# Transformer layer: mLSTM and retention mixer, routed experts, gated embedding

A Trainium2 kernel in Tile, and a series of changes to it. Each change is traced through the code, then its result is given.

The kernel runs one layer over 1024 tokens of width 1024, with each large fp32 matmul split into three products of high and low parts in `mm3`. `Weights` streams weight units through a small ring of raw and split tiles, while side generators are advanced by `pump` between matmul blocks. `outproj` adds the projection to the residual in `hb`, computes router logits into `LG`, and stores the normalised rows in `z_dram`. `route` turns `LG` into gather and scatter indices, and each expert's rows are gathered into one of two `xg` tiles, the first two in `route`. `moe` transposes them, runs the expert and scatters to `Y_dram`. Tracked tile accesses and slot releases supply the waits between engines and DMAs, and `tail` combines `h_dram`, `Y_dram` and `e_dram`.

## The inputs

The reference program's inputs, by name, type and shape:

~~~text
x: float32 [1, 1024, 1024]
p: float32 [1, 1, 1024, 256]
positions: int32 [1, 1024]
attn_norm: float32 [1, 1024]
w_in: float32 [1, 1024, 4104]
conv_w: float32 [1, 4, 1024]
conv_b: float32 [1, 1024]
b_igate: float32 [1, 4]
b_fgate: float32 [1, 4]
ret_gn: float32 [1, 512]
ml_gn: float32 [1, 512]
w_out: float32 [1, 1024, 1024]
moe_norm: float32 [1, 1024]
w_group: float32 [1, 1024, 4]
b_group: float32 [1, 4]
w_router: float32 [1, 1024, 32]
b_router: float32 [1, 32]
w1: float32 [1, 32, 1024, 512]
w3: float32 [1, 32, 1024, 512]
w2: float32 [1, 32, 512, 1024]
w_ple_up: float32 [1, 256, 1024]
ple_norm: float32 [1, 1024]
ple_gate_norm: float32 [1, 1024]
w_ple_gate: float32 [1, 1024, 1024]
final_norm: float32 [1024]
~~~

## The kernel

This version passes the check below. Parts that the changes do not touch are left out, as marked.

~~~python
import math
from collections import deque
from contextlib import ExitStack
import numpy as np
import concourse.bass as bass
import concourse.tile as tile
from concourse import mybir
F32 = mybir.dt.float32
F32R = mybir.dt.float32r
BF = mybir.dt.bfloat16
I32 = mybir.dt.int32
AF = mybir.ActivationFunctionType
OP = mybir.AluOpType
AX = mybir.AxisListType
PSUM = bass.MemoryType.PSUM
DRAM = bass.MemoryType.DRAM
T = 1024
D = 1024
P = 128
NT = T // P
KD = D // P
RH, RD = 8, 64
MH, MD = 4, 128
CW = 4
NE = 32
NG = 4
EPG = 8
FE = 512
PLE = 256
EPS = 1e-6
ROPE_BASE = 10000.0
CONST = {}
def _const_pack():
    cols = []
    def put(name, a):
        a = np.asarray(a, np.float64).reshape(P, -1).astype(np.float32)
        o = sum(c.shape[1] for c in cols)
        CONST[name] = (o, o + a.shape[1])
        cols.append(a)
# ... lines 40 to 59 left out
_CONST_ARRAY = _const_pack()
class Weights:
    def __init__(self, nc, raw_tile, hl_tile):
        self.nc = nc
        self.raw_tile = raw_tile
        self.hl_tile = hl_tile
        self.units = []
        self.raw = {}
        self.hl = {}
        self.nf = 0
        self.ns = 0
        self.ahead = 3
    def add(self, *units):
        first = len(self.units)
        self.units.extend(units)
        return list(range(first, len(self.units)))
# ... lines 76 to 87 left out
    def split_to(self, n):
        while self.ns < min(n, len(self.units)):
            u = self.ns
            self.fetch_to(u + 1)
            _, kk, w = self.units[u]
            h, l = self.hl_tile(u)
            r = self.raw.pop(u)
            m = kk * w
            self.nc.scalar.activation(h[:, :m], r[:, :m], AF.Copy)
            self.nc.vector.tensor_tensor(l[:, :m], r[:, :m], h[:, :m].bitcast(F32), op=OP.subtract)
            self.hl[u] = (h[:, :m].rearrange("p (k n) -> p k n", k=kk),
                          l[:, :m].rearrange("p (k n) -> p k n", k=kk))
            self.ns += 1
            self.fetch_to(self.ns + self.ahead)
    def get(self, u, look=1):
        self.split_to(u + 1 + look)
        return self.hl[u]
def rows_of(ap, k0, kk, c0, c1):
    return ap[k0 * P:(k0 + kk) * P, c0:c1].rearrange("(k p) n -> p k n", p=P)
def bcast_rows(ap1d, n):
    return bass.AP(tensor=ap1d.tensor, offset=ap1d.offset, ap=[[0, P], [1, n]])
class Layer:
# ... lines 110 to 120 left out
    def pump(self, n=None):
        self.due += self.pace if n is None else n
        while self.due >= 1.0 and self.side:
            try:
                next(self.side[0])
                self.due -= 1.0
            except StopIteration:
                self.side.popleft()
        self.due = min(self.due, 1.0)
    def drain(self):
        while self.side:
            self.pump(1)
    def mark(self, label):
        self.marks.append((label, self.lastmm.ins.name))
    def mm3(self, out, lh, ll, rh, rl, first, last):
        mm = self.nc.tensor.matmul
        self.lastmm = mm(out, lh, rh, start=first, stop=False)
        mm(out, lh, rl, start=False, stop=False)
        mm(out, ll, rh, start=False, stop=last)
    def rstd(self, out, ss, n):
        g = self.nc.gpsimd
        g.tensor_scalar(out, ss, 1.0 / n, EPS, op0=OP.mult, op1=OP.add)
        g.tensor_tensor(out, out, self.neghalf[:, :out.shape[-1]], op=OP.pow)
    def split_pair(self, h, l, src):
        self.nc.scalar.activation(h, src, AF.Copy)
        self.nc.vector.tensor_tensor(l, src, h.bitcast(F32), op=OP.subtract)
    def build(self):
        tc, nc = self.tc, self.nc
        with ExitStack() as ctx:
            ctx.enter_context(tc.manual_schedule())
            self.cp = ctx.enter_context(tc.tile_pool(name="const", bufs=1))
            self.dp = ctx.enter_context(tc.tile_pool(name="dram", bufs=1, space=DRAM))
            self.ring = ctx.enter_context(tc.tile_pool(name="ring", bufs=1))
            self.psA = ctx.enter_context(tc.tile_pool(name="psA", bufs=4, space=PSUM))
            self.psB = ctx.enter_context(tc.tile_pool(name="psB", bufs=4, space=PSUM))
            self.xp = ctx.enter_context(tc.tile_pool(name="xp", bufs=2, side="right"))
# ... lines 157 to 161 left out
    def consts(self):
        nc, cp, i = self.nc, self.cp, self.i
        n = _CONST_ARRAY.shape[1]
        self.cst = cp.tile([P, n], F32, name="cst")
# ... lines 166 to 174 left out
        self.neghalf = cp.tile([P, 16], F32, name="neghalf")
        nc.vector.memset(self.neghalf, -0.5)
        self.gbc = cp.tile([P, D], F32, name="gbc")
    def mixer(self):
# ... lines 179 to 182 left out
        attR = ctxR.enter_context(tc.tile_pool(name="attR", bufs=1, side="right"))
        attM = ctxM.enter_context(tc.tile_pool(name="attM", bufs=1, side="right"))
        self.h_dram = self.dp.tile([T, D], F32, name="h_dram")
        self.y_dram = self.dp.tile([T, D], F32, name="y_dram")
        self.z_dram = self.dp.tile([T, D], F32, name="z_dram")
        self.e_dram = self.dp.tile([T, D], F32, name="e_dram")
        self.Y_dram = self.dp.tile([2 * T, D], F32, name="Y_dram")
        self.mg_dram = self.dp.tile([2, 16, P], F32, name="mg_dram")
        W = self.W = Weights(nc, lambda u: self.ring.tile([P, 2048], F32, name="raw", bufs=3),
                             lambda u: (self.ring.tile([P, 2048], F32R, name="wh", bufs=2),
                                        self.ring.tile([P, 2048], F32R, name="wl", bufs=2)))
        w_in = i["w_in"][0]
        def unit(k0, *cols):
            return ([rows_of(w_in, k0, 4, a, b) for a, b in cols], 4, sum(b - a for a, b in cols))
# ... lines 197 to 209 left out
        XH = self.XH = xp.tile([P, KD, 512], F32R, name="XH", bufs=1)
        XL = self.XL = xp.tile([P, KD, 512], F32R, name="XL", bufs=1)
        cur = {}
        def new_qk():
            cur["q"] = attM.tile([P, MH, 512], F32, name="qT", tag="qT")
            cur["k"] = attM.tile([P, MH, 512], F32, name="kT", tag="kT")
        def xslot(t):
            if t % 4 < 2:
                return xp.tile([P, D], F32, name="xt")
            return attM.tile([P, D], F32, name="x%d" % t, tag="qT" if t % 4 == 2 else "kT")
        self.xslot = xslot
        V = attM.tile([P, 4, MH, MD + 1], F32, name="V")
        MO = attM.tile([P, 4, 512], F32, name="MO")
        RV = attR.tile([P, 4, RH, RD], F32, name="RV")
        RG = attR.tile([P, 4, 512], F32, name="RG")
        gI = attM.tile([P, 4, MH], F32, name="gI")
        gF = attM.tile([P, 4, MH], F32, name="gF")
        carry = attM.tile([P, 8, 3], F32, name="carry")
        S = attM.tile([P, MH, MD + 1], F32, name="S")
        R = attR.tile([P, 4, P], F32, name="R")
        Mc = attM.tile([P, MH], F32, name="Mc")
        xt = {}
        def x_load(t):
            xt[t] = xslot(t)
            nc.sync.dma_start(xt[t], i["x"][0, t * P:(t + 1) * P, :])
        def x_norm(t):
            x = xt[t]
            sq = attR.tile([P, D], F32, name="sq", tag="sc")
            st = attR.tile([P, 2], F32, name="xst", bufs=2)
            nc.scalar.activation(sq, x, AF.Square, accum_out=st[:, 0:1])
            self.rstd(st[:, 1:2], st[:, 0:1], D)
            nc.vector.scalar_tensor_tensor(x, x, st[:, 1:2], self.gbc, op0=OP.mult, op1=OP.mult)
        def x_trans(t, src, dst=None):
            for b in range(2):
                p = psB.tile([P, 4, P], F32, name="pb")
                for k in range(4):
                    nc.tensor.transpose(p[:, k, :], src[:, (4 * b + k) * P:(4 * b + k + 1) * P], self.ident)
                s = slice((t % 4) * P, (t % 4) * P + P)
                self.split_pair(XH[:, 4 * b:4 * b + 4, s], XL[:, 4 * b:4 * b + 4, s], p)
# ... lines 249 to 262 left out
        RQ = attR.tile([P, 4, 512], F32, name="RQ")
        RK = attR.tile([P, 4, 512], F32, name="RK")
        gb = attM.tile([P, 8], F32, name="gb")
        nc.gpsimd.dma_start(gb[:, 0:4], bcast_rows(i["b_igate"][0], 4))
        nc.gpsimd.dma_start(gb[:, 4:8], bcast_rows(i["b_fgate"][0], 4))
        cv = [attR.tile([CW + 1, 512], F32, name="cv", tag=tg) for tg in ("qc", "kc")]
# ... lines 269 to 271 left out
        pos_i = attR.tile([P, NT], I32, name="pos_i")
        nc.gpsimd.dma_start(pos_i, i["positions"][0].rearrange("(t p) -> p t", p=P))
        cw = attM.tile([P, 8, CW + 1], F32, name="cw")
        def conv_taps():
            p = psB.tile([P, 8, CW + 1], F32, name="pb")
            for b in range(8):
                nc.tensor.transpose(p[:, b, :], cv[b // 4][:, (b % 4) * P:(b % 4 + 1) * P],
                                    self.ident[:CW + 1, :CW + 1])
            nc.vector.tensor_copy(cw, p)
            yield
# ... lines 282 to 285 left out
        C = attR.tile([P, NT, RD // 2], F32, name="C")
        Sn = attR.tile([P, NT, 2, RD // 2], F32, name="Sn")
        def rope_tables():
            n = NT * RD // 2
            ang = attR.tile([P, D], F32, name="ang", tag="sc")
            w = attM.tile([P, 512], F32, name="rpw", tag="kw")
            pf = attR.tile([P, NT], F32, name="pf")
# ... lines 293 to 324 left out
        def flush_conv():
            while pending:
                a = pending.pop()
                nc.scalar.activation(a, a, AF.Silu)
# ... lines 329 to 342 left out
        def rotary(t, n, ps, dst):
            x = ps.rearrange("p (h s f) -> p h s f", h=RH, s=2)
            d = dst[:, n, :].rearrange("p (h s f) -> p h s f", h=RH, s=2)
            b = attR.tile([P, RH, 2, RD // 2], F32, name="rb", bufs=1)
# ... lines 347 to 378 left out
        UT = attM.tile([P, 16], F32, name="UT")
        MP = attM.tile([P, 4, MH], F32, name="MP")
        EXA = attM.tile([P, 48], F32, name="EXA")
        EXB = attM.tile([P, 48], F32, name="EXB")
        def gates(half):
            f = gF.rearrange("p n h -> p (n h)")
            w = attM.tile([P, 16], F32, name="gw1")
            lf = attM.tile([P, 16], F32, name="glf")
# ... lines 387 to 391 left out
            pb = psB.tile([P, 4, P], F32, name="pb")
            nc.tensor.matmul(pb[:, 0, 0:16], self.causal, lf, start=True, stop=True)
            nc.tensor.matmul(pb[:, 1, 0:16], self.ones, lf, start=True, stop=True)
            b = attM.tile([P, 32], F32, name="gbl")
# ... lines 396 to 399 left out
            p2 = psB.tile([P, 4, P], F32, name="pb")
            nc.tensor.transpose(p2[:16, 0, :], UT, self.ident)
            u = attM.tile([16, P], F32, name="gu")
            nc.vector.tensor_copy(u, p2[:16, 0, :])
            cm = attM.tile([16, P], F32, name="gcm")
            nc.vector.tensor_tensor_scan(cm, u, u, -3.0e38, op0=OP.max, op1=OP.max)
            dg = attM.tile([16, 16], F32, name="gdg")
# ... lines 407 to 409 left out
            me = attM.tile([P, 16], F32, name="gme")
            for n in range(4):
# ... lines 412 to 414 left out
                mcur = MP[:, n + 1, :] if False else attM.tile([P, MH], F32, name="gmc", bufs=2)
# ... lines 416 to 418 left out
            dg2 = attM.tile([16, 16], F32, name="gdg2")
            mpc = attM.tile([16, 1], F32, name="gmpc")
            nc.vector.tensor_tensor(dg2, self.ident[:16, :16], mp[:16, :], op=OP.mult)
            nc.vector.tensor_reduce(mpc, dg2, axis=AX.X, op=OP.add)
            mg = attM.tile([16, P], F32, name="gmg")
# ... lines 424 to 435 left out
        def mg_load(half, n):
            m = mgbs[half, n] = attM.tile([P, MH, P], F32, name="mgb", bufs=2)
            nc.gpsimd.dma_start(m.rearrange("p h c -> p (h c)"), bcast_rows(self.mg_dram[half, n * 4], MH * P))
        def ml_chunk(half, n):
# ... lines 440 to 448 left out
            Ex = attM.tile([P, MH, P], F32, name="Ex")
# ... lines 450 to 460 left out
            pt = psB.tile([P, 4, P], F32, name="pb")
            for h in range(MH):
                nc.tensor.transpose(pt[:, h, :], kT[:, h, s], self.ident)
            psc = psB.tile([P, 4, P], F32, name="pb")
            for h in range(MH):
                nc.tensor.matmul(psc[:, h, :], kT[:, h, s], qT[:, h, s], start=True, stop=True)
            kw = attM.tile([P, MH, P], F32, name="kw", tag="kw")
# ... lines 468 to 470 left out
            pn = [psB.tile([P, 2, 256], F32, name="pb") for _ in range(2)]
# ... lines 472 to 477 left out
            if t + 1 < NT:
                pk = [psB.tile([P, 2, 256], F32, name="pb") for _ in range(2)]
# ... lines 480 to 485 left out
            hm = attM.tile([P, MH, P], F32, name="hm", bufs=2)
            st = attM.tile([P, 4, MH], F32, name="mst", bufs=2)
# ... lines 488 to 503 left out
        def ret_chunk(half, n):
            t = half * 4 + n
            qc = attR.tile([P, 4, P], F32, name="qc", tag="qc")
            kc = attR.tile([P, 4, P], F32, name="kc", tag="kc")
            for src, dst in ((RQ, qc), (RK, kc)):
                pt = psB.tile([P, 4, P], F32, name="pb")
# ... lines 510 to 513 left out
            sc = attR.tile([P, RH, P], F32, name="sc", tag="sc")
            ps = [psB.tile([P, 4, P], F32, name="pb") for _ in range(2)]
# ... lines 516 to 523 left out
            po = psB.tile([P, RH, RD], F32, name="pb")
# ... lines 525 to 528 left out
            if t + 1 < NT:
                pk = psB.tile([P, 4, P], F32, name="pb")
# ... lines 531 to 536 left out
            sq = attR.tile([P, RH, RD], F32, name="rb")
            st = attR.tile([P, 3, RH], F32, name="rst", bufs=2)
# ... lines 539 to 547 left out
            yr = attR.tile([P, RH, RD], F32, name="yr", bufs=2)
# ... lines 549 to 563 left out
        def late(half, j, first_tile, prepare):
            t = first_tile
            if 0 <= j <= 3:
                prepare(t + j)
            if j >= 5:
                x_trans(t + j - 5, xt[t + j - 5])
        def late_last(first_tile):
            x_trans(first_tile + 3, xt[first_tile + 3])
        def y_load(t):
            assert (t, 0) in self.y_done and (t, 1) in self.y_done
            xt[t] = self.xslot(t)
            nc.sync.dma_start(xt[t], self.y_dram[t * P:(t + 1) * P, :])
        def y_mul(t):
            nc.vector.tensor_tensor(xt[t], xt[t], self.gbc, op=OP.mult)
        self.late, self.late_last, self.y_load, self.y_mul = late, late_last, y_load, y_mul
        for gi, (half, g, units) in enumerate(plan):
            if g == "mq":
                new_qk()
            accs = [psA.tile([P, 512], F32, name="acc") for _ in range(4)]
            last = half == 0 and g == "rv"
            self.pace = self.PACE[half].get(g, 1.0)
            if g == "rv":
                for m in range(4):
                    if half:
                        y_load(m)
                    else:
                        x_load(4 + m)
                if half:
                    nc.sync.dma_start(self.gbc[:, :512], bcast_rows(i["ret_gn"][0], 512))
                    nc.sync.dma_start(self.gbc[:, 512:], bcast_rows(i["ml_gn"][0], 512))
            for ui, u in enumerate(units):
                H, L = W.get(u)
                N = H.shape[-1]
                for n in range(4):
                    s = slice(n * P, n * P + P)
                    if g == "m1" and ui == 0:
                        if not half and n < 3:
                            x_trans(n + 1, xt[n + 1])
                        if half and n == 0:
                            late_last(4)
                    for kk in range(4):
                        k = ui * 4 + kk
                        first, fin = k == 0, k == KD - 1
                        if g in ("mq", "mk"):
                            self.mm3(accs[n], H[:, kk, s], L[:, kk, s], XH[:, k, :], XL[:, k, :], first, fin)
                        else:
                            self.mm3(accs[n][:, :N], XH[:, k, s], XL[:, k, s], H[:, kk, :], L[:, kk, :], first, fin)
                    if g not in ("mq", "mk"):
                        flush_conv()
                    if ui == 1:
                        evac(half, g, n, accs[n])
                        if g == "rv" and n == 0:
                            self.side.append(pipe([ret_chunk(half, m) for m in range(4)]))
                    if last:
                        late(half, ui * 4 + n, 4, x_norm)
                    if half and g == "rv":
                        late(half, ui * 4 + n, 0, y_mul)
                    self.pump()
            self.mark("in %d %s" % (half, g))
            if g == "m1":
                if not half:
                    self.side.append(conv_taps())
                self.side.append(gates(half))
                if not half:
                    self.side.append(rope_tables())
            if g == "mk":
                self.side.append(pipe([ml_chunk(half, m) for m in range(4)]))
        ctxM.close()
    def outproj(self):
# ... lines 633 to 635 left out
        NL = NG + NE
        ctxP = ExitStack()
        post = ctxP.enter_context(tc.tile_pool(name="post", bufs=1))
        mn = self.gbc
        wgr = post.tile([P, KD, NL], F32, name="wgr")
        nc.gpsimd.dma_start(wgr[:, :, :NG], rows_of(i["w_group"][0], 0, KD, 0, NG))
        nc.gpsimd.dma_start(wgr[:, :, NG:], rows_of(i["w_router"][0], 0, KD, 0, NE))
        gcol = post.tile([P, KD], F32, name="gcol")
        nc.gpsimd.dma_start(gcol, i["moe_norm"][0].rearrange("(k p) -> p k", p=P))
        bgr = post.tile([P, NL], F32, name="bgr")
        nc.gpsimd.dma_start(bgr[:, :NG], bcast_rows(i["b_group"][0], NG))
        nc.gpsimd.dma_start(bgr[:, NG:], bcast_rows(i["b_router"][0], NE))
        hb = {}
        def x_again(half, c):
            hb[half, c] = post.tile([P, 4, 512], F32, name="hb", bufs=3)
            nc.gpsimd.dma_start(hb[half, c], i["x"][0, half * 512:half * 512 + 512, c * 512:c * 512 + 512]
                                .rearrange("(n p) d -> p n d", p=P))
        x_again(0, 0)
        x_again(0, 1)
        nc.gpsimd.tensor_tensor(wgr, wgr, gcol[:, :, None].to_broadcast([P, KD, NL]), op=OP.mult)
        self.xslot = lambda t: (self.xp.tile([P, D], F32, name="xt") if t % 4 < 2
                                else post.tile([P, D], F32, name="z", bufs=2))
        junk = post.tile([P, 512], BF, name="junk")
        sts = {}
        zT = {}
        def square(t, c):
            if t not in sts:
                sts[t] = post.tile([P, 4], F32, name="zst", bufs=4)
            nc.scalar.activation(junk, hb[t // 4, c][:, t % 4], AF.Square, accum_out=sts[t][:, c:c + 1])
        def norm(t):
            st = sts[t]
            v.tensor_tensor(st[:, 2:3], st[:, 0:1], st[:, 1:2], op=OP.add)
            self.rstd(st[:, 3:4], st[:, 2:3], D)
        def h_trans(t, c):
            q = zT[t, c] = post.tile([P, 4, P], F32, name="zT", bufs=4)
            p = psB.tile([P, 4, P], F32, name="pb")
            for k in range(4):
                nc.tensor.transpose(p[:, k, :], hb[t // 4, c][:, t % 4, k * P:k * P + P], self.ident)
            if c:
                v.tensor_copy(q, p)
            else:
                nc.scalar.activation(q, p, AF.Copy)
        def z_store(t):
            z = post.tile([P, D], F32, name="z", bufs=2)
            for c in range(2):
                s = slice(c * 512, c * 512 + 512)
                if t < 4:
                    v.scalar_tensor_tensor(z[:, s], hb[t // 4, c][:, t % 4], sts[t][:, 3:4], mn[:, s],
                                           op0=OP.mult, op1=OP.mult)
                else:
                    nc.scalar.activation(z[:, s], hb[t // 4, c][:, t % 4], AF.Copy, scale=sts[t][:, 3:4])
            if t >= 4:
                nc.gpsimd.tensor_tensor(z, z, mn, op=OP.mult)
            nc.gpsimd.dma_start(self.z_dram[t * P:(t + 1) * P, :], z)
        lg = {}
        def logits(t, c):
            if not c:
                lg[t] = psB.tile([P, 512], F32, name="pb")
            p = lg[t]
            for k in range(c * 4, c * 4 + 4):
                nc.tensor.matmul(p[:, :NL], zT[t, k // 4][:, k % 4], wgr[:, k, :], start=k == 0, stop=k == KD - 1)
            if c:
                v.scalar_tensor_tensor(self.LG[:, t, :], p[:, :NL], sts[t][:, 3:4], bgr, op0=OP.mult, op1=OP.add)
        def h_store(half, c):
            nc.sync.dma_start(self.h_dram[half * 512:half * 512 + 512, c * 512:c * 512 + 512]
                                .rearrange("(n p) d -> p n d", p=P), hb[half, c])
        def first_tiles():
            for t in range(4):
# ... lines 704 to 718 left out
        def out_half(half, pumps, before, after):
            for c in range(2):
                if half == 0 and c == 1:
                    for m in range(4):
                        self.y_load(4 + m)
                accs = [psA.tile([P, 512], F32, name="acc") for _ in range(4)]
                _, _, units = self.oplan[half * 2 + c]
                for ui, u in enumerate(units):
                    H, L = W.get(u)
                    for n in range(4):
                        s = slice(n * P, n * P + P)
                        if c == 0 and ui == 0 and n == 0:
                            self.late_last(half * 4)
                        before(c, ui, n)
                        for kk in range(4):
                            k = ui * 4 + kk
                            self.mm3(accs[n], XH[:, k, s], XL[:, k, s], H[:, kk, :], L[:, kk, :], k == 0, k == KD - 1)
                        if ui == 1:
                            v.tensor_tensor(hb[half, c][:, n], accs[n], hb[half, c][:, n], op=OP.add)
                            if n == 3:
                                h_store(half, c)
                        after(c, ui, n)
                        if half == 0 and c == 1:
                            self.late(1, ui * 4 + n, 4, self.y_mul)
                        self.pump(pumps)
                self.mark("out %d %d" % (half, c))
                if half == 0 and c == 0:
                    x_again(1, 0)
        none = lambda c, ui, n: None
# ... lines 748 to 756 left out
        def before(c, ui, n):
            if c and ui:
                square(4 + n, 0)
                h_trans(4 + n, 0)
                if n == 3:
                    fill()
                if n:
                    logits(3 + n, 0)
        def after(c, ui, n):
            if c and ui:
                if n > 1:
                    last_b(2 + n)
                if n:
                    last_a(3 + n)
        def last_a(t):
            square(t, 1)
            norm(t)
            h_trans(t, 1)
        def last_b(t):
            logits(t, 1)
            z_store(t)
# ... lines 778 to 793 left out
    def open_expert_ring(self):
        tc, i, W = self.tc, self.i, self.W
        self.ctxB, self.ctxC = ExitStack(), ExitStack()
        self.rawB_pool = self.ctxB.enter_context(tc.tile_pool(name="rawB", bufs=1, side="right"))
# ... lines 798 to 803 left out
        def two(w):
            return [([rows_of(w, k0, 4, 0, FE)], 4, FE) for k0 in (0, 4)]
# ... lines 806 to 817 left out
        def raw(u):
            j = (u - m0) % n
            if u < m0 or j < 3:
                return old_raw(u)
            if j < 3 + self.NB:
                return self.rawB_pool.tile([P, 2048], F32, name="rawB", bufs=self.NB)
            return self.rawC_pool.tile([P, 2048], F32, name="rawC", bufs=self.NC_)
        def hl(u):
            j = (u - m0) % 4
            if u < m0 or j >= 2:
                return old_hl(u)
            X = (self.XL if j else self.XH).rearrange("p k n -> p (k n)")
            return X[:, 0:2048], X[:, 2048:4096]
        W.raw_tile, W.hl_tile = raw, hl
        W.ahead = 3 + self.NB
    def open_post_ring(self):
        W = self.W
        self.rawC_pool = self.ctxC.enter_context(self.tc.tile_pool(name="rawC", bufs=1, reuse_waits="tile"))
        W.ahead = 3 + self.NB + self.NC_
        W.fetch_to(W.ns + W.ahead)
    def ple_setup(self):
        tc, nc, i = self.tc, self.nc, self.i
        self.ctxL = ExitStack()
        pp = self.ctxL.enter_context(tc.tile_pool(name="plep", bufs=2, side="right"))
        self.plep = pp
        self.pn = pp.tile([P, D], F32, name="pn", bufs=1)
        nc.gpsimd.dma_start(self.pn, bcast_rows(i["ple_norm"][0], D))
        self.ptile = {}
        self.ple_engine = nc.gpsimd
        self.ple_load(0)
        self.ple_load(1)
        self.LG = pp.tile([P, NT, NG + NE], F32, name="LG", bufs=1)
        self.xg = [self.xp.tile([P, D], F32, name="xt") for _ in range(2)]
        for x in self.xg:
            nc.gpsimd.memset(x, 0.0)
    def ple_load(self, t):
        self.ptile[t] = self.plep.tile([P, PLE], F32, name="pt")
        self.nc.sync.dma_start(self.ptile[t], self.i["p"][0, 0, t * P:(t + 1) * P, :])
    def ple(self):
        nc, i, pp = self.nc, self.i, self.plep
        raw, pt, accs, sts = self.ptile, {}, {}, {}
        def prep(t):
            x = raw.pop(t)
            p = self.psB.tile([P, 4, P], F32, name="pb")
            for k in range(2):
                nc.tensor.transpose(p[:, k, :], x[:, k * P:(k + 1) * P], self.ident)
            th = pp.tile([P, 2, P], F32R, name="pth")
            tl = pp.tile([P, 2, P], F32R, name="ptl")
            self.split_pair(th, tl, p[:, 0:2])
            pt[t] = (th, tl)
            if t + 2 < NT:
                self.ple_load(t + 2)
        def finish(t):
            e = pp.tile([P, D], F32, name="e")
            st, acc = sts.pop(t), accs.pop(t)
            for c in range(2):
                s = slice(c * 512, c * 512 + 512)
                nc.scalar.activation(e[:, s], acc[c], AF.Copy, scale=st[:, 3:4])
            self.ple_engine.tensor_tensor(e, e, self.pn, op=OP.mult)
            nc.sync.dma_start(self.e_dram[t * P:(t + 1) * P, :], e)
        prep(0)
        H, L = self.W.get(self.ple_unit, 0)
        junk = pp.tile([P, 512], BF, name="pjunk", bufs=1)
        yield
        for t in range(NT):
            st = sts[t] = pp.tile([P, 4], F32, name="est")
            acc = accs[t] = [self.psA.tile([P, 512], F32, name="acc") for _ in range(2)]
            for c in range(2):
                s = slice(c * 512, c * 512 + 512)
                if c and t + 1 < NT:
                    prep(t + 1)
                th, tl = pt[t]
                for k in range(2):
                    self.mm3(acc[c], th[:, k], tl[:, k], H[:, k, s], L[:, k, s], k == 0, k == 1)
                nc.scalar.activation(junk, acc[c], AF.Square, accum_out=st[:, c:c + 1])
                if c:
                    nc.gpsimd.tensor_tensor(st[:, 2:3], st[:, 0:1], st[:, 1:2], op=OP.add)
                    self.rstd(st[:, 3:4], st[:, 2:3], D)
                elif t:
                    finish(t - 1)
                yield
        finish(NT - 1)
        yield
    def route_setup(self):
        nc, cp, pp = self.nc, self.cp, self.plep
        self.E12 = cp.tile([P, NT, 2], F32, name="E12")
        self.P12 = cp.tile([P, NT, 2], F32, name="P12")
        self.vals = cp.tile([P, NT, 2, 6], BF, name="vals")
        nc.vector.tensor_copy(self.vals[:, :, :, 0:3], self.slot)
        self.Mz = [pp.tile([P, 7, NE], BF, name="Mz", bufs=2) for _ in range(2)]
        for m in self.Mz:
            nc.vector.memset(m, 0.0)
        self.trib = pp.tile([P, P], BF, name="trib", bufs=1)
        nc.vector.tensor_tensor(self.trib, self.causal, self.ident, op=OP.subtract)
        self.onesb = pp.tile([P, P], BF, name="onesb", bufs=1)
        nc.vector.tensor_copy(self.onesb, self.ones)
        self.INV = pp.tile([P, NE, 3], F32, name="INV", bufs=1)
        self.idx_g = cp.tile([P, NE], I32, name="idx_g")
        self.idx_s = cp.tile([P, NE], I32, name="idx_s")
        self.gate = cp.tile([P, NE], F32, name="gate")
        self.cnt = cp.tile([P, NE], F32, name="cnt")
    def route(self, t0):
        nc, pp, psB = self.nc, self.plep, self.psB
        v = nc.vector
        last = t0 > 0
        ts = slice(t0, t0 + 4)
        def tl(shape, dt=F32, name=None, bufs=1):
            return pp.tile([P] + shape, dt, name=name, bufs=bufs)
        def bc(ap, shape):
            return ap.to_broadcast([P] + shape)
# ... lines 928 to 930 left out
        M = Mz[:, 3:7]
        pc = psB.tile([P, 4, P], F32, name="pb")
        pre = pc[:, 0].rearrange("p (t e) -> p t e", t=4)
        if last:
            for t in range(4):
                nc.tensor.matmul(pre, self.onesb, bc(self.Mz[0][:, 3 + t, None, :], [4, NE]), start=t == 0, stop=False)
        g = self.LG[:, ts, 0:NG]
        e = self.LG[:, ts, NG:].rearrange("p t (g e) -> p t g e", g=NG)
# ... lines 939 to 953 left out
        O = tl([4, 2, NE], name="O")
# ... lines 955 to 965 left out
        for j in range(1, 4):
            nc.tensor.matmul(pre, self.onesb, Mz[:, 3 - j:7 - j], start=not last and j == 1, stop=False)
        nc.tensor.matmul(pre, self.trib, M, start=False, stop=True)
        sh = [4, 2, NE, 3]
        R = tl(sh, BF, name="rhs")
# ... lines 971 to 978 left out
        pi = psB.tile([P, 512], F32, name="pb")
        ohs = []
        for t in range(4):
            for k in range(2):
# ... lines 983 to 985 left out
                nc.tensor.matmul(pi[:, :NE * 3], oh, R[:, t, k].rearrange("p e s -> p (e s)"),
                                 start=t == 0 and k == 0, stop=t == 3 and k == 1)
        yield
        pi3 = pi[:, :NE * 3].rearrange("p (e s) -> p e s", s=3)
        I = self.INV
        if not last:
            v.tensor_scalar(I[:, :, 0], pi3[:, :, 0], 4.0 * T, None, op0=OP.add)
            v.tensor_copy(I[:, :, 1:3], pi3[:, :, 1:3])
        else:
            v.tensor_tensor(I, pi3, I, op=OP.add)
            v.scalar_tensor_tensor(self.idx_g, I[:, :, 1], float(P), I[:, :, 0], op0=OP.mult, op1=OP.add)
            self.gather(0)
            v.scalar_tensor_tensor(self.idx_s, I[:, :, 2], float(P), I[:, :, 0], op0=OP.mult, op1=OP.add)
            self.gather(1)
            self.ple_engine = nc.vector
# ... lines 1001 to 1007 left out
        G = tl([4, 2], name="G")
# ... lines 1009 to 1016 left out
        R = tl(sh, BF, name="rhs")
# ... lines 1018 to 1023 left out
        pg_ = psB.tile([P, 512], F32, name="pb")
# ... lines 1025 to 1031 left out
        p3 = pg_[:, :NE * 3].rearrange("p (e s) -> p e s", s=3)
        if not last:
            v.tensor_copy(self.gate, p3[:, :, 0])
        for j in range(0 if last else 1, 3):
            v.tensor_tensor(self.gate, self.gate, p3[:, :, j], op=OP.add)
        yield
    def gather(self, e):
        self.nc.gpsimd.indirect_dma_start(
            out=self.xg[e % 2], out_offset=None, in_=self.z_dram,
            in_offset=bass.IndirectOffsetOnAxis(ap=self.idx_g[:, e:e + 1], axis=0),
            bounds_check=T - 1, oob_is_err=False)
    def moe(self):
        tc, nc, W = self.tc, self.nc, self.W
# ... lines 1045 to 1048 left out
        ep = self.ep = ctxE.enter_context(tc.tile_pool(name="ep", bufs=1, side="right", reuse_waits="tile"))
        xg, gather = self.xg, self.gather
        self.scat = []
        XT, HT = {}, {}
        def trans_x(e):
            XT[e] = self.transposed(xg[e % 2], KD, "xth", "xtl")
        def trans_h(e, h):
            HT[e] = self.transposed(h, 4, "hth", "htl")
        def gemm1(e, which, acc):
            th, tl = XT[e]
            for ui, u in enumerate(self.eu[e, which]):
                H, L = W.get(u, 2)
                for kk in range(4):
                    k = ui * 4 + kk
                    self.mm3(acc, th[:, k], tl[:, k], H[:, kk], L[:, kk], k == 0, k == KD - 1)
        def gemm2(e):
            th, tl = HT.pop(e)
            y = self.gbc
            acc = [psB.tile([P, 512], F32, name="pb") for _ in range(2)]
            for ui, u in enumerate(self.eu[e, 2]):
                H, L = W.get(u, 2)
                for c in range(2):
                    s = slice(c * 512, c * 512 + 512)
                    for kk in range(2):
                        k = ui * 2 + kk
                        self.mm3(acc[c], th[:, k], tl[:, k], H[:, kk, s], L[:, kk, s], k == 0, k == 3)
            for c in range(2):
                nc.scalar.activation(y[:, c * 512:c * 512 + 512], acc[c], AF.Copy, scale=self.gate[:, e:e + 1])
            st = nc.gpsimd.indirect_dma_start(
                out=self.Y_dram, out_offset=bass.IndirectOffsetOnAxis(ap=self.idx_s[:, e:e + 1], axis=0),
                in_=y, in_offset=None, bounds_check=2 * T - 1, oob_is_err=False)
            for o in self.scat:
                tc.declare_no_dep(st.ins, o.ins, reason="rows of another expert")
            self.scat.append(st)
        hs = {}
        trans_x(0)
        self.overflow_list()
        for e in range(NE + 1):
            if e < NE:
                a = psA.tile([P, 512], F32, name="acc")
                b = psA.tile([P, 512], F32, name="acc")
                if e + 2 < NE:
                    gather(e + 2)
                gemm1(e, 1, a)
                s = ep.tile([P, 512], F32, name="silu")
                nc.scalar.activation(s, a, AF.Silu)
            if e:
                trans_h(e - 1, hs.pop(e - 1))
            if e < NE:
                gemm1(e, 3, b)
                h = ep.tile([P, 512], F32, name="h")
# ... lines 1100 to 1108 left out
    def overflow_list(self):
        nc, cp, pp = self.nc, self.cp, self.ep
        v = nc.vector
        NBK = 16
        cnt = self.cnt
        thr = pp.tile([P, 8], F32, name="thr", bufs=1)
        v.tensor_scalar(thr, self.block[:, 0:8], float(P), float(P), op0=OP.mult, op1=OP.add)
        big = pp.tile([P, NE, 7], F32, name="obig", tag="silu")
        sh = [P, NE, 7]
        v.tensor_tensor(big, cnt[:, :, None].to_broadcast(sh), thr[:, None, 0:7].to_broadcast(sh), op=OP.is_gt)
        nb = pp.tile([P, NE], F32, name="onb", bufs=1)
        v.tensor_reduce(nb, big, axis=AX.X, op=OP.add)
        ce = pp.tile([P, NE], F32, name="oce", bufs=1)
        v.tensor_tensor_scan(ce, self.ones[:, :NE], nb, 0.0, op0=OP.mult, op1=OP.add)
        le = pp.tile([P, NBK, NE], F32, name="ole", tag="h")
        sh = [P, NBK, NE]
        v.tensor_tensor(le, ce[:, None, :].to_broadcast(sh), self.block[:, :, None].to_broadcast(sh), op=OP.is_le)
        lst = pp.tile([P, NBK, 2], F32, name="olst", bufs=1)
        v.tensor_reduce(lst[:, :, 0], le, axis=AX.X, op=OP.add)
        v.tensor_tensor(le, le, nb[:, None, :].to_broadcast(sh), op=OP.mult)
        w = pp.tile([P, NBK], F32, name="ow", bufs=1)
        v.tensor_reduce(w, le, axis=AX.X, op=OP.add)
        v.tensor_tensor(w, self.block, w, op=OP.subtract)
        v.tensor_scalar(lst[:, :, 1], w, float(P), float(P), op0=OP.mult, op1=OP.add)
        el = pp.tile([P, NBK], I32, name="oel", bufs=1)
        v.tensor_scalar(w, lst[:, :, 0], float(NE - 1), None, op0=OP.min)
        v.tensor_copy(el, w)
        self.trip = cp.tile([1, 1], I32, name="trip")
        v.tensor_copy(self.trip, ce[0:1, NE - 1:NE])
        self.lst_dram = self.dp.tile([NBK, P, 2], F32, name="lst_dram")
        self.el_dram = self.dp.tile([NBK, P], I32, name="el_dram")
        nc.gpsimd.dma_start(self.lst_dram.rearrange("j p s -> p j s"), lst)
        nc.gpsimd.dma_start(self.el_dram.rearrange("j p -> p j"), el)
    def overflow(self):
# ... lines 1143 to 1146 left out
        with tc.For_i(0, trip, 1) as j:
            ov = ep.tile([P, 2], F32, name="ov", bufs=1)
            nc.gpsimd.dma_start(ov, self.lst_dram[bass.ds(j, 1)].rearrange("o p s -> p (o s)"))
            er = ep.tile([1, P], I32, name="oer", bufs=1)
            nc.sync.dma_start(er, self.el_dram[bass.ds(j, 1)])
            e = nc.sync.value_load(er[0:1, 0:1], min_val=0, max_val=NE - 1)
            def unit(src, kk, n):
                raw = self.rawB_pool.tile([P, 2048], F32, name="rawB", bufs=self.NB)
                nc.sync.dma_start(raw.rearrange("p (k n) -> p k n", k=kk), src)
                h = self.rawB_pool.tile([P, 2048], F32R, name="rawBh", tag="rawB", bufs=self.NB)
                l = self.rawB_pool.tile([P, 2048], F32R, name="rawBl", tag="rawB", bufs=self.NB)
                self.split_pair(h, l, raw)
                return h.rearrange("p (k n) -> p k n", k=kk), l.rearrange("p (k n) -> p k n", k=kk)
            ne = ep.tile([P, NT, 2], F32, name="one", bufs=1)
            q = ep.tile([P, NT, 2], F32, name="oq", bufs=1)
# ... lines 1162 to 1164 left out
            pi = psB.tile([P, 512], F32, name="pb")
            for t in range(NT):
                for k in range(2):
                    oh = ep.tile([P, P], BF, name="ooh", bufs=2)
                    v.tensor_scalar(oh, self.iota, q[:, t, k:k + 1], None, op0=OP.is_equal)
                    nc.tensor.matmul(pi[:, :6], oh, self.vals[:, t, k, :], start=t + k == 0,
                                     stop=t == NT - 1 and k == 1)
            I = ep.tile([P, 10], F32, name="oinv", bufs=1)
            ix = ep.tile([P, 2], I32, name="oidx", bufs=1)
# ... lines 1174 to 1177 left out
            v.tensor_tensor(I[:, 9:10], I[:, 9:10], I[:, 5:6], op=OP.add)
            x = self.xg[0]
            nc.gpsimd.indirect_dma_start(
                out=x, out_offset=None, in_=self.z_dram,
                in_offset=bass.IndirectOffsetOnAxis(ap=ix[:, 0:1], axis=0), bounds_check=T - 1, oob_is_err=False)
            th, tl = self.transposed(x, KD, "xth", "xtl")
            ab = []
            for w in (i["w1"][0], i["w3"][0]):
                acc = psA.tile([P, 512], F32, name="acc")
                for ui in range(2):
                    H, L = unit(w[bass.ds(e, 1), ui * 512:ui * 512 + 512, :]
# ... lines 1189 to 1193 left out
            s = ep.tile([P, 512], F32, name="silu")
            nc.scalar.activation(s, ab[0], AF.Silu)
            h = ep.tile([P, 512], F32, name="h")
            v.tensor_tensor(h, ab[1], s, op=OP.mult)
            th, tl = self.transposed(h, 4, "hth", "htl")
            acc = [psB.tile([P, 512], F32, name="pb") for _ in range(2)]
            for ui in range(2):
                H, L = unit(i["w2"][0][bass.ds(e, 1), ui * 256:ui * 256 + 256, :]
# ... lines 1202 to 1213 left out
    def transposed(self, src, n, nh, nl):
        nc = self.nc
        th = self.ep.tile([P, n, P], F32R, name=nh)
        tl = self.ep.tile([P, n, P], F32R, name=nl)
        for b in range(n // 4):
            p = self.psB.tile([P, 4, P], F32, name="pb")
            for k in range(4):
                nc.tensor.transpose(p[:, k, :], src[:, (4 * b + k) * P:(4 * b + k + 1) * P], self.ident)
            self.split_pair(th[:, 4 * b:4 * b + 4], tl[:, 4 * b:4 * b + 4], p)
        return th, tl
    def tail(self):
# ... lines 1225 to 1230 left out
        tp = ctxT.enter_context(tc.tile_pool(name="tp", bufs=2, reuse_waits="tile"))
        gn = tp.tile([P, D], F32, name="pgn", bufs=1)
        fn = tp.tile([P, D], F32, name="fn", bufs=1)
# ... lines 1234 to 1236 left out
        def load(t):
            r = slice(t * P, (t + 1) * P)
            ts = [tp.tile([P, D], F32, name=nm, bufs=4) for nm in ("th", "ty0", "ty1", "te")]
            nc.sync.dma_start(ts[0], self.h_dram[r])
            nc.sync.dma_start(ts[1], self.Y_dram[r])
            nc.sync.dma_start(ts[2], self.Y_dram[T + t * P:T + (t + 1) * P])
            nc.sync.dma_start(ts[3], self.e_dram[r])
            ld[t] = ts
        gt = {}
        def prep(t):
            h, y0, y1, e = ld[t]
            st = tp.tile([P, 2], F32, name="tst")
            nc.vector.tensor_tensor(y0, y0, y1, op=OP.add)
            nc.vector.tensor_tensor(h, h, y0, op=OP.add)
            nc.scalar.activation(y0, h, AF.Square, accum_out=st[:, 0:1])
            self.rstd(st[:, 1:2], st[:, 0:1], D)
            nc.vector.scalar_tensor_tensor(y1, h, st[:, 1:2], gn, op0=OP.mult, op1=OP.mult)
        def trans(t):
            y1 = ld[t][2]
            th = tp.tile([P, KD, P], F32R, name="gth")
            tl = tp.tile([P, KD, P], F32R, name="gtl")
            for b in range(2):
                p = psB.tile([P, 4, P], F32, name="pb")
                for k in range(4):
                    nc.tensor.transpose(p[:, k, :], y1[:, (4 * b + k) * P:(4 * b + k + 1) * P], self.ident)
                self.split_pair(th[:, 4 * b:4 * b + 4], tl[:, 4 * b:4 * b + 4], p)
            gt[t] = (th, tl)
        def gemm(t):
            th, tl = gt.pop(t)
            acc = [psA.tile([P, 512], F32, name="acc") for _ in range(2)]
            for c in range(2):
                for ui in range(2):
                    H, L = W.get(self.gate_units[c * 2 + ui], 0)
# ... lines 1270 to 1273 left out
        def finish(t, acc):
            h, y0, y1, e = ld.pop(t)
            st = tp.tile([P, 2], F32, name="tst2")
            o = y0
            for c in range(2):
                s = slice(c * 512, c * 512 + 512)
                nc.scalar.activation(o[:, s], acc[c], AF.Sigmoid)
                nc.vector.tensor_tensor(o[:, s], o[:, s], e[:, s], op=OP.mult)
                nc.vector.tensor_tensor(o[:, s], o[:, s], h[:, s], op=OP.add)
            nc.scalar.activation(e, o, AF.Square, accum_out=st[:, 0:1])
            self.rstd(st[:, 1:2], st[:, 0:1], D)
            nc.vector.scalar_tensor_tensor(o, o, st[:, 1:2], fn, op0=OP.mult, op1=OP.mult)
            nc.sync.dma_start(self.out[0, t * P:(t + 1) * P, :], o)
# ... lines 1287 to 1302 left out
def build(tc, ins, out, dbg=None):
    l = Layer(tc, ins, out, dbg)
    l.build()
    return l
_INS = ["x", "p", "positions", "attn_norm", "w_in", "conv_w", "conv_b", "b_igate", "b_fgate", "ret_gn", "ml_gn",
        "w_out", "moe_norm", "w_group", "b_group", "w_router", "b_router", "w1", "w3", "w2", "w_ple_up",
        "ple_norm", "ple_gate_norm", "w_ple_gate", "final_norm"]
def kernel(**inputs):
# ... lines 1311 to 1314 left out
    for name in _INS + ["consts"]:
        a = _CONST_ARRAY if name == "consts" else np.ascontiguousarray(inputs[name])
        arrays["in_" + name] = a
        ins[name] = nc.dram_tensor("in_" + name, a.shape, mybir.dt.from_np(a.dtype), kind="ExternalInput").ap()
    out = nc.dram_tensor("out_0", (1, T, D), F32, kind="ExternalOutput").ap()
# ... lines 1320 to 1324 left out
~~~

## The check

Each version is built for the chip and then run in the instruction-level simulator with its race detector on. The run must end, and the outputs must be finite and agree with the reference within bounds. A version can fail by a data race (a PSUM bank conflict among them), a semaphore race, a deadlock, NaN or inf, wrong values, a read of memory that it has not written, or a refusal by the build. The simulator fills memory that was never written with NaN and refuses most reads of bytes that still belong to an earlier tile. Tile gives a tile its slot at its first write; tiles of one tag take their slots in the order in which the code first writes them, while other ready work may be reordered; a deadlock over slots is found when the kernel is built.

## Change 1, to the kernel above

This one passes the check and is taken as given; a later change starts from it.

~~~diff
--- before.py
+++ after.py
@@ -676,7 +676,12 @@
             else:
                 nc.scalar.activation(q, p, AF.Copy)
         def z_store(t):
-            z = post.tile([P, D], F32, name="z", bufs=2)
+            if t < 6:
+                z = post.tile([P, D], F32, name="z", bufs=2)
+            else:
+                if t == 6:
+                    hb[2, 0] = post.tile([P, 4, 512], F32, name="hb", bufs=3)
+                z = hb[2, 0].rearrange("p n d -> p (n d)")[:, (t - 6) * D:(t - 5) * D]
             for c in range(2):
                 s = slice(c * 512, c * 512 + 512)
                 if t < 4:
@@ -842,22 +847,24 @@
         self.plep = pp
         self.pn = pp.tile([P, D], F32, name="pn", bufs=1)
         nc.gpsimd.dma_start(self.pn, bcast_rows(i["ple_norm"][0], D))
-        self.ptile = {}
-        self.ple_engine = nc.gpsimd
-        self.ple_load(0)
-        self.ple_load(1)
+        self.ple_late = False
         self.LG = pp.tile([P, NT, NG + NE], F32, name="LG", bufs=1)
         self.xg = [self.xp.tile([P, D], F32, name="xt") for _ in range(2)]
-        for x in self.xg:
-            nc.gpsimd.memset(x, 0.0)
-    def ple_load(self, t):
-        self.ptile[t] = self.plep.tile([P, PLE], F32, name="pt")
-        self.nc.sync.dma_start(self.ptile[t], self.i["p"][0, 0, t * P:(t + 1) * P, :])
+        pt = pp.tile([P, 2 * PLE], F32, name="pt", bufs=1)
+        nc.gpsimd.memset(self.xg[0][:, 512:], 0.0)
+        self.ptile = {}
+        t = 0
+        for x, n in ((self.xg[0], 2), (self.xg[1], 4), (pt, 2)):
+            nc.gpsimd.dma_start(x[:, :n * PLE].rearrange("p (t d) -> p t d", t=n),
+                                i["p"][0, 0, t * P:(t + n) * P, :].rearrange("(t p) d -> p t d", p=P))
+            for j in range(n):
+                self.ptile[t + j] = x[:, j * PLE:(j + 1) * PLE]
+            t += n
     def ple(self):
         nc, i, pp = self.nc, self.i, self.plep
-        raw, pt, accs, sts = self.ptile, {}, {}, {}
+        pt, accs, sts = {}, {}, {}
         def prep(t):
-            x = raw.pop(t)
+            x = self.ptile[t]
             p = self.psB.tile([P, 4, P], F32, name="pb")
             for k in range(2):
                 nc.tensor.transpose(p[:, k, :], x[:, k * P:(k + 1) * P], self.ident)
@@ -865,15 +872,18 @@
             tl = pp.tile([P, 2, P], F32R, name="ptl")
             self.split_pair(th, tl, p[:, 0:2])
             pt[t] = (th, tl)
-            if t + 2 < NT:
-                self.ple_load(t + 2)
         def finish(t):
             e = pp.tile([P, D], F32, name="e")
             st, acc = sts.pop(t), accs.pop(t)
             for c in range(2):
                 s = slice(c * 512, c * 512 + 512)
-                nc.scalar.activation(e[:, s], acc[c], AF.Copy, scale=st[:, 3:4])
-            self.ple_engine.tensor_tensor(e, e, self.pn, op=OP.mult)
+                if self.ple_late:
+                    nc.vector.scalar_tensor_tensor(e[:, s], acc[c], st[:, 3:4], self.pn[:, s],
+                                                   op0=OP.mult, op1=OP.mult)
+                else:
+                    nc.scalar.activation(e[:, s], acc[c], AF.Copy, scale=st[:, 3:4])
+            if not self.ple_late:
+                nc.gpsimd.tensor_tensor(e, e, self.pn, op=OP.mult)
             nc.sync.dma_start(self.e_dram[t * P:(t + 1) * P, :], e)
         prep(0)
         H, L = self.W.get(self.ple_unit, 0)
@@ -884,7 +894,7 @@
             acc = accs[t] = [self.psA.tile([P, 512], F32, name="acc") for _ in range(2)]
             for c in range(2):
                 s = slice(c * 512, c * 512 + 512)
-                if c and t + 1 < NT:
+                if not c and t + 1 < NT:
                     prep(t + 1)
                 th, tl = pt[t]
                 for k in range(2):
@@ -996,8 +1006,7 @@
             v.scalar_tensor_tensor(self.idx_g, I[:, :, 1], float(P), I[:, :, 0], op0=OP.mult, op1=OP.add)
             self.gather(0)
             v.scalar_tensor_tensor(self.idx_s, I[:, :, 2], float(P), I[:, :, 0], op0=OP.mult, op1=OP.add)
-            self.gather(1)
-            self.ple_engine = nc.vector
+            self.ple_late = True
             self.W.split_to(self.m0 + 3)
         yield
         v.tensor_tensor(w4, g, b4(gm), op=OP.subtract)
@@ -1081,6 +1090,7 @@
                 tc.declare_no_dep(st.ins, o.ins, reason="rows of another expert")
             self.scat.append(st)
         hs = {}
+        gather(1)
         trans_x(0)
         self.overflow_list()
         for e in range(NE + 1):
~~~

## Change 2, to the kernel above

~~~diff
--- before.py
+++ after.py
@@ -676,7 +676,12 @@
             else:
                 nc.scalar.activation(q, p, AF.Copy)
         def z_store(t):
-            z = post.tile([P, D], F32, name="z", bufs=2)
+            if t < 6:
+                z = post.tile([P, D], F32, name="z", bufs=2)
+            else:
+                if t == 6:
+                    hb[2, 0] = post.tile([P, 4, 512], F32, name="hb", bufs=3)
+                z = hb[2, 0].rearrange("p n d -> p (n d)")[:, (t - 6) * D:(t - 5) * D]
             for c in range(2):
                 s = slice(c * 512, c * 512 + 512)
                 if t < 4:
@@ -1081,6 +1086,7 @@
                 tc.declare_no_dep(st.ins, o.ins, reason="rows of another expert")
             self.scat.append(st)
         hs = {}
+        gather(1)
         trans_x(0)
         self.overflow_list()
         for e in range(NE + 1):
~~~

This change builds the last two `z` tiles in a further `hb` tile, and issues `gather(1)` again in `moe` in addition to the call in `route`. Two things are to be checked: whether `hb[2, 0]` takes its slot only after the last use of the tile that held it, and whether `xg[1]` holds expert 1's rows, ordered after both gathers, when `trans_x(1)` reads it.

The tag `hb` has three slots. `z_store(6)` and `z_store(7)` still read `hb[1, 0]` and `hb[1, 1]`, so `hb[2, 0]` takes the third slot, last held by a tile of half 0. That tile's late readers are `square`, `h_trans` and `z_store` for `t` 0 to 3. The tag `zst` has four slots, so `square(7, 0)`, in `before` at `n` = 3, waits until `logits(3, 1)` and `z_store(3)` have read `sts[3]`; tiles 4 to 6 wait likewise for 0 to 2. `z_store(6)` needs `norm(6)`, which `after` calls later. The old readers all come first, and two tiles of 1024 columns fill the 2048 exactly.

`route` calls `self.gather(1)`, and `moe` repeats it with the same `idx_g` column and `z_dram`. Both write `xg[1]`, so the second waits for the first's completion, the order that the Trainium skill's page "DMA: Bandwidth & Descriptors" asks for. In iteration 1, `gemm1(1, 1, a)` looks up `XT[1]` directly after `gather(3)`, so `trans_x(1)` stands in iteration 0. It reads expert 1's rows after both gathers.

Verdict: it passes the check.

Result: the version passed the check.

## Change 3, on top of change 2

~~~diff
--- before.py
+++ after.py
@@ -1086,7 +1086,6 @@
                 tc.declare_no_dep(st.ins, o.ins, reason="rows of another expert")
             self.scat.append(st)
         hs = {}
-        gather(1)
         trans_x(0)
         self.overflow_list()
         for e in range(NE + 1):
~~~

This change removes the `gather(1)` call that stands before `trans_x(0)` in `moe`, leaving the one in `route`. Two things are to be checked: whether the call in `route` fills `xg[1]` with expert 1's rows after `idx_g` is complete, and whether nothing else writes `xg[1]` between that call and the reads of `trans_x(1)`.

In the second `route`, one `v.scalar_tensor_tensor(self.idx_g, ...)` writes all 32 columns of `idx_g`. `self.gather(0)` and `self.gather(1)` stand after it. `gather(1)` takes `idx_g[:, 1:2]` as offsets, and `xg[1]` as destination because 1 % 2 is 1. The tracked write of `idx_g` makes the gather wait, so `xg[1]` receives expert 1's rows by finished indices.

The `memset` of both `xg` tiles stands in `ple_setup`, which also creates the `LG` that `route` reads, so it comes first. `ple_load` puts the `p` tiles into `pt` tiles of their own, not into `xg`. In `moe`, iteration 0 calls `gather(2)`, which writes `xg[0]`; `gather(3)`, for `xg[1]`, belongs to iteration 1. There `gemm1(1, 1, a)` follows `gather(3)` directly and looks up `XT[1]`, so `trans_x(1)` was traced in iteration 0, and `gather(3)` waits for its transposes. The removed call copied the same rows by the same index column, so `xg[1]` has the same content without it.

Verdict: it passes the check.

Result: the version passed the check.

## Change 4, on top of change 1

~~~diff
--- before.py
+++ after.py
@@ -864,7 +864,7 @@
         nc, i, pp = self.nc, self.i, self.plep
         pt, accs, sts = {}, {}, {}
         def prep(t):
-            x = self.ptile[t]
+            x = self.xg[t // 4][:, t % 4 * PLE:t % 4 * PLE + PLE]
             p = self.psB.tile([P, 4, P], F32, name="pb")
             for k in range(2):
                 nc.tensor.transpose(p[:, k, :], x[:, k * P:(k + 1) * P], self.ident)
~~~

This change makes `prep` compute its source as a slice of `xg[t // 4]` instead of looking it up in `self.ptile`. Two things are to be checked: whether the columns selected for each `t` are those into which `ple_setup` loaded tile `t` of `p`, and whether every `prep` that reads `xg[0]` is issued before `gather(0)` overwrites it.

The loop in `ple_setup` loads 2, 4 and 2 tiles: tiles 0 and 1 into columns 0:512 of `xg[0]`, tiles 2 to 5 into `xg[1]`, and tiles 6 and 7 into `pt`. The new expression assumes four tiles in each `xg`. For `t` = 0 and 1 it selects the right columns. For `t` = 2 and 3 it selects columns 512:768 and 768:1024 of `xg[0]`, which `nc.gpsimd.memset(self.xg[0][:, 512:], 0.0)` cleared. For `t` = 4 to 7 it selects the four quarters of `xg[1]`, which hold tiles 2 to 5. The mapping is wrong for six of eight tiles.

`gather(0)` writes rows across all 1024 columns of `xg[0]`, and `prep` now reads that tile four times instead of twice. Whichever comes first, columns 512:1024 hold zeros or rows of `z_dram`, never tile 2 or 3 of `p`, so this order cannot mend the first place. All these values are finite and written, so nothing is refused. `finish` stores wrong rows 256 to 1023 in `e_dram`, and `tail` multiplies the gate by them.

Verdict: it gives wrong values.

Result: the version gave wrong values.

~~~text
output 0 (1, 1024, 1024): relative error 1.031e+00 (under 2e-2 is asked for); farthest at (0, 426, 80): -39.738277435302734 for 32.560726165771484
~~~
